# A change to a kernel

A Trainium2 kernel in raw Bass. Each change is traced through the code before it is run; then its result is given, and at the end why.

## The inputs

From the reference program:

~~~python
D_MODEL = 1024
BATCH = 1
SEQ = 512
DEPTH = 1
CHUNK = 64
Q_BLOCK = 128
PLE_DIM = 256
D_MIX = D_MODEL
D_ATTN = D_MIX // 2
D_CONV = D_MIX - D_ATTN
N_HEADS_A = 4
HEAD_DIM_V = D_ATTN // N_HEADS_A
HEAD_DIM_QK = HEAD_DIM_V // 2
CONV_WIDTH = 3
N_IN_PARTS = 8
D_IN = 4 * D_ATTN + 4 * D_CONV
EPS = 1e-6
SUBLN_EPS = 1e-5
N_META = 16
MLA_HEADS = 8
MLA_Q_RANK = 384
MLA_KV_RANK = 256
MLA_NOPE = 128
MLA_ROPE = 64
MLA_V = 128
ROPE_HALF = MLA_ROPE // 2
ROPE_THETA = 10000.0
GLA_HEADS = 4
GLA_DK = D_MODEL // 2
GLA_DV = D_MODEL
GLA_HK = GLA_DK // GLA_HEADS
GLA_HV = GLA_DV // GLA_HEADS
GLA_GATE_RANK = 16
GLA_TAU = 16.0
GLA_CHUNK = 16
PEER_HEADS = 8
PEER_NKEYS = 128
PEER_EXPERTS = PEER_NKEYS * PEER_NKEYS
PEER_QDIM = 256
PEER_HALF = PEER_QDIM // 2
PEER_TOPK = 16
PEER_BLOCK = 16
SPLITS = (MLA_Q_RANK, MLA_KV_RANK, MLA_ROPE, GLA_DK, GLA_DK, GLA_DV, GLA_GATE_RANK, GLA_DV, D_MODEL, D_MODEL)
_drawn_inputs = setup_inputs
def setup_inputs(seed=0):
    out = dict(first_inputs(seed))
    for name, value in second_inputs(seed + 1).items():
        if name != "x":
            out[name + "_2"] = value
    return out
def setup_inputs(seed=0):
    import zlib
    import numpy as np
    out = dict(_drawn_inputs(seed))
    spreads = {}
    factors = {'lambda_k1': 2.709,
     'lambda_q2': 2.903,
     'subln_gain': 3.712,
     'post_norm_gain': 2.822,
     'ple_norm_gain': 4.058,
     'norm_mix_2': 3.971,
     'mla_q_norm_2': 8.0,
     'mla_kv_norm_2': 8.0,
     'qn_nope_2': 8.0,
     'qn_pe_2': 8.0,
     'kn_nope_2': 8.0,
     'kn_pe_2': 8.0,
     'gla_b_a_2': 3.8,
     'gla_norm_2': 22.13,
     'norm_ffn_2': 25.768}
    for name, (base, spread) in spreads.items():
        noise = np.random.default_rng([zlib.crc32(name.encode()), seed]).standard_normal(out[name].shape)
        drawn = base * np.exp(spread * noise) if base else spread * noise
        out[name] = __import__('jax').numpy.asarray(drawn.astype(out[name].dtype))
    for name, factor in factors.items():
        out[name] = (out[name] * factor).astype(out[name].dtype)
    return out
~~~

## The kernel

This version passes the check below. Parts that the changes do not touch are left out, as marked.

~~~python
from contextlib import ExitStack
import numpy as np
import concourse.bass as bass
from concourse import mybir
F32 = mybir.dt.float32
BF16 = mybir.dt.bfloat16
F32R = mybir.dt.float32r
U32 = mybir.dt.uint32
ALU = mybir.AluOpType
ACT = mybir.ActivationFunctionType
AX_X = mybir.AxisListType.X
P = 128
D = 1024
KD = D // P
T = 512
TT = T // P
META = 16
TM = T + META
# ... lines 19 to 22 left out
SCALE_A = DQK ** -0.5
SLOPES = [2.0 ** (-8.0 * (h + 1) / HA) for h in range(HA)]
LAMBDA_INIT = 0.8 - 0.6
HM = 8
ROPE = 64
SCALE_M = (128 + ROPE) ** -0.5
# ... lines 29 to 31 left out
TAU = 16.0
# ... lines 33 to 38 left out
HALF = 64
# ... lines 40 to 56 left out
for _name, _n in (("ident", P), ("ones", P), ("heads64", P), ("rot", P), ("iota", P), ("dist", T),
                  ("levels", 8 * P), ("reset", TM), ("cos", TM), ("sin", TM)):
# ... lines 59 to 61 left out
VEC = {}
_at = 0
for _name, _n in (("pre", 8), ("mix", 8), ("subln", 1), ("conv", 12), ("post", 8), ("ple", 8), ("qnorm", 3),
                  ("kvnorm", 2), ("qn", 1), ("kn", 1), ("qp", 1), ("kp", 1), ("ba", 4), ("gnorm", 2),
                  ("ffn", 8), ("lam", 4), ("eps", 1), ("subeps", 1)):
# ... lines 67 to 70 left out
WEIGHTS = ([(name, 8, 256, True) for name in FRONT]
           + [(f"wo{m}", 8, 256, True) for m in range(4)] + [("ple", 2, 1024, False)]
           + [(f"pg{m}", 8, 256, True) for m in range(4)]
           + [("cq0", 8, 256, True), ("cq1", 8, 128, True), ("ckv0", 8, 128, True), ("ckv1", 8, 128, True),
              ("kpe0", 8, 128, True), ("uqn0", 3, 512, False), ("uqn1", 3, 512, False), ("uqp", 3, 512, False),
              ("ukv0", 2, 1024, False), ("ukv1", 2, 1024, False), ("gq0", 8, 256, True), ("gq1", 8, 256, True)]
# ... lines 77 to 82 left out
WSLOT = 2048
PIECE = 512
NW = 4
NU = 2
WN = {w[0]: n for n, w in enumerate(WEIGHTS)}
WAT = {}
_at = 0
for _name, _k, _n, _ in WEIGHTS:
    WAT[_name] = _at
    _at += _k * _n
SPLIT = [w[0] for w in WEIGHTS if w[3]]
UNITS_A = [(h, i) for h in range(HA) for i in range(TT)]
UNITS_M = [(h, i) for h in range(HM) for i in range(TT)]
SIDE_A = {u: (name[:-1], int(name[-1]))
# ... lines 97 to 103 stand in the diff
assert len(SIDE_M) == len(SIDES)
HALF_M = TM // 2
MF = slice(T - HALF_M, T + HALF_M)
EARLY, LATE = slice(0, ROPE), slice(P - ROPE, P)
def psum_jobs():
    jobs = [("lam",), ("ss", "n1")]
    jobs += [("q", 0), ("k", 0), ("turn",), ("v", 0)]
    jobs += [("S", 0), ("S", 1)]
    for u, (h, i) in enumerate(UNITS_A):
        if h and i == 0:
            jobs.append(("O", h - 1))
        if u in AHEAD_A:
            jobs.append(SIDE_A[u])
        jobs.append(("T", u))
        if u + 2 < len(UNITS_A):
            jobs.append(("S", u + 2))
        if u == 10:
            jobs.append(("ss", "sl0"))
        if u in SIDE_A and u not in AHEAD_A:
            jobs.append(SIDE_A[u])
    jobs.append(("O", HA - 1))
    jobs += [("wo", 0), ("ss", "sl1")]
    jobs += [("wo", m) for m in (1, 2, 3)] + [("ple", 0), ("ss", "post")] + [("ple", m) for m in (1, 2, 3)]
    jobs.append(("ss", "ple"))
# ... lines 128 to 146 stand in the diff
            jobs.append(("MO", h - 1))
        jobs.append(("MT", u))
        if u + 2 < len(UNITS_M):
            jobs.append(("MS", u + 2))
        if u in SIDE_M:
            jobs.append(SIDE_M[u])
    jobs.append(("MO", HM - 1))
    jobs.append(("z", 0))
    jobs += [("gv", 3, t) for t in range(1, TT + 1)]
    for h in range(HG):
        jobs += [("lev", h, 0), ("ta", h)] + [("lev", h, n) for n in (1, 2, 3)]
        if h + 1 < HG:
            jobs.append(("z", h + 1))
        jobs += [("lev", h, 4), ("lev", h, 5), ("oa", h), ("lev", h, 6), ("lev", h, 7), ("kd", h), ("st", h), ("go", h)]
    jobs.append(("gg", 0))
    jobs += [("ss", f"g{h}") for h in range(HG)]
# ... lines 163 to 166 left out
    jobs.append(("ss", "ffn"))
    jobs += [("pq", 0)]
    for h in range(HP):
        if h + 1 < HP:
            jobs.append(("pq", h + 1))
        jobs.append(("ps", h))
    return {key: n for n, key in enumerate(jobs)}
# ... lines 174 to 176 left out
def last_job(name):
    special = {"ple": ("ple", 3), "uqn0": ("uqn", 1), "uqn1": ("uqn", 3), "uqp": ("uqp", 1), "ukv0": ("kn", HM - 1),
               "ukv1": ("mv", TT)}
# ... lines 180 to 183 left out
NORMS = ([("n1", D, True), ("sl0", 128, False), ("sl1", 128, False), ("post", D, True), ("ple", D, True),
          ("mix", D, True), ("cq", 384, True), ("ckv", 256, False), ("kpe", 64, False)]
         + [(f"qn{m}", 128, False) for m in range(4)] + [(f"qp{m}", 64, False) for m in range(2)]
         + [(f"kn{h}", 128, False) for h in range(HM)] + [(f"g{h}", 256, False) for h in range(HG)]
         + [("ffn", D, True)])
NORM = {n[0]: k for k, n in enumerate(NORMS)}
def squared_count(name):
    return sum(n[1] != D for n in NORMS[:NORM[name] + 1])
BIG = [n[0] for n in NORMS if n[1] == D]
def build(nc, A):
    ctx = ExitStack()
    with ctx:
# ... lines 196 to 208 left out
        sqbuf = sb("sqbuf", [P, KD * TM])
        rt = sb("rt", [P, 2, 1056])
# ... lines 211 to 214 left out
        def C(name, a=0, b=None):
            at, n = CONST[name]
            return cst[:, at + a:at + (n if b is None else b)]
        def V(name, i=0):
            at, _ = VEC[name]
            return vec[:, at + i:at + i + 1]
        def view(start, *dims):
            n = int(np.prod(dims))
            assert start + n <= AREA, (start, dims)
            flat = area[:, start:start + n]
            if len(dims) == 1:
                return flat
            if len(dims) == 2:
                return flat.rearrange("p (a b) -> p a b", a=dims[0])
            return flat.rearrange("p (a b c) -> p a b c", a=dims[0], b=dims[1])
        def blocks(start, width=T):
            return area_parts[:, start:start + KD * width].rearrange("p (k t) -> p k t", k=KD)
        xs = resid[:, :, 0:T]
        hs = normed_x[:, :, 0:T]
        small_sq = [sqbuf[:, 0:1056], sqbuf[:, 1056:2112]]
        sq_hi = sqbuf[:, 2112:4224]
# ... lines 236 to 260 left out
        qn = view(0, HM, T)
        qp = view(4096, 4, T)
        kn = view(6144, HM, TM)
        mv = view(10368, TT, 1024)
# ... lines 265 to 267 left out
        ckv = view(17024, 2, TM)
# ... lines 269 to 272 left out
        kp = kp_wide[1]
        rot_tmp = view(19584, 1056)
# ... lines 275 to 365 left out
        squared = sem("squared")
        squares = sem("squares")
        rooted = sem("rooted")
        normed = sem("normed")
# ... lines 370 to 425 left out
        def pair(key):
            n = JOB[key] % NPAIR
            return ps[:, 2 * n:2 * n + 2, :]
        def flat(key):
            return pair(key).rearrange("p a b -> p (a b)")
        def when_filled(eng, key):
            eng.wait_ge(filled[JOB[key] % NPAIR], JOB[key] // NPAIR + 1)
        def when_emptied(eng, key):
            eng.wait_ge(emptied[JOB[key] % NPAIR], JOB[key] // NPAIR + 1)
        def fills(ins, key):
            ins.then_inc(filled[JOB[key] % NPAIR], 1)
        def empties(ins, key):
            ins.then_inc(emptied[JOB[key] % NPAIR], 1)
        def slot(ring, index, name):
            _, k, n, _ = WEIGHTS[WN[name]]
            return ring[:, index * WSLOT:index * WSLOT + k * n].rearrange("p (k n) -> p k n", k=k)
        def W(name):
            return slot(wring, WN[name] % NW, name)
        def W_parts(name):
            return slot(wparts, NW + SPLIT.index(name) % NU, name), slot(wparts, WN[name] % NW, name)
        def unit_scores(u):
            n = META + (UNITS_M[u][1] + 1) * P
# ... lines 448 to 454 stand in the diff
            at = 4 + 2 * (n % 2)
            return ps[:, at:at + 2, :].rearrange("p b (t n) -> p (b t) n", t=2)
        block = ctx.enter_context(nc.Block())
        @block.sync
        def _(sp):
            sp.dma_start(vec[:, :], A["vecs"]).then_inc(first_consts, 16)
            sp.dma_start(cst[:, 0:2 * P], A["consts"][:, 0:2 * P]).then_inc(first_consts, 16)
            for m in range(4):
                sp.dma_start(resid[:, 2 * m:2 * m + 2, 0:T], A["xT"][:, 2 * m:2 * m + 2, :]).then_inc(x_first[m], 16)
                part = slice(512 * m, 512 * m + 512)
                sp.dma_start(wring[:, part], A["weights"][:, part]).then_inc(w_first[m], 16)
            for g, (name, k, n, _) in enumerate(WEIGHTS):
                if g == 0:
                    continue
# ... lines 469 to 474 left out
                if name == "gq1":
                    sp.wait_ge(roped, 1)
                    sp.dma_start(kp_wide[0][EARLY, :], kp[LATE, :]).then_inc(kp_doubled, 16)
# ... lines 478 to 559 left out
        def _(pe):
            def claim(key):
                if JOB[key] >= NPAIR:
                    n = JOB[key] - NPAIR
                    pe.wait_ge(emptied[n % NPAIR], n // NPAIR + 1)
# ... lines 565 to 582 left out
            def split_arrived(name):
                pe.wait_ge(weights_split, SPLIT.index(name) + 1)
# ... lines 585 to 630 left out
            def tokens(key, name, tiles, src, k_tiles, col0, width):
                claim(key)
                arrived(name)
                out = flat(key)
                w = W(name)
                at = 0
                for t in tiles:
                    n = P if t < TT else META
                    t0 = META + t * P if t < TT else 0
                    for c in range(0, width, 512):
                        for k in range(k_tiles):
                            mm = pe.matmul(out[0:n, at:at + 512], src[:, k, t0:t0 + n],
                                           w[:, k, col0 + c:col0 + c + 512], start=(k == 0), stop=(k == k_tiles - 1))
                        at += 512
                fills(mm, key)
            def sums(name, ones, groups, width=T, rows=slice(0, P)):
                key = ("ss", name)
                claim(key)
                pe.wait_ge(squared, squared_count(name))
                sq = norm_sq(name)
                out = flat(key)
                base = MF.start if width == TM else 0
                for a, starts in enumerate(groups):
                    for at, src_at, w in pieces(width):
                        o = base + a * 512 + at
                        for n, c in enumerate(starts):
                            mm = pe.matmul(out[:, o:o + w], ones[rows, :], sq[rows, c + src_at:c + src_at + w],
                                           start=(n == 0), stop=(n == len(starts) - 1))
                fills(mm, key)
            def big_sums(name, width=T, pairs=range(4)):
# ... lines 661 to 663 left out
                sq = norm_sq(name)[:, 0:KD * width].rearrange("p (k t) -> p k t", k=KD)
                for m in pairs:
                    pe.wait_ge(squares, 4 * BIG.index(name) + m + 1)
# ... lines 667 to 672 left out
            ident, ones, heads64 = C("ident"), C("ones"), C("heads64")
# ... lines 674 to 715 left out
            def turn_root():
                claim(("turn",))
                pe.wait_ge(rooted, 1)
# ... lines 719 to 755 left out
            for u, (h, i) in enumerate(UNITS_A):
# ... lines 757 to 760 left out
                claim(("T", u))
# ... lines 762 to 764 left out
                fills(mm, ("T", u))
                if u + 2 < len(UNITS_A):
                    scores_a(u + 2)
                if u == 10:
                    sums("sl0", ones, [[0], [T]])
# ... lines 770 to 776 left out
            def mix_out(m, a, ks):
                key = ("wo", m)
                if a == 0 and ks[0] == 4:
                    claim(key)
# ... lines 781 to 787 left out
                if a == 1 and ks[-1] == 3:
                    fills(mm, key)
            conv_ks, head_ks = (4, 5, 6, 7), (0, 1, 2, 3)
            mix_out(0, 0, conv_ks)
            sums("sl1", ones, [[0], [T]])
# ... lines 793 to 810 left out
            def latent_query(c, pairs):
                key = ("cq", c)
                if pairs[0] == 0:
                    claim(key)
# ... lines 815 to 822 left out
                if pairs[-1] == 3:
                    fills(mm, key)
            big_sums("mix", TM, (0, 1, 2))
            latent_query(0, (0,))
            big_sums("mix", TM, (3,))
            latent_query(0, (1, 2, 3))
            latent_query(1, range(4))
            project_h(("ckv", 0), TM, ready=KD)
            sums("cq", ones, [[0, T, 2 * T]])
            project_h(("ckv", 1), TM)
            project_h(("kpe", 0), TM)
            sums("ckv", ones, [[0, TM]], TM)
            def rotate_key():
                claim(("rot", "kpe"))
                pe.wait_ge(normed, NORM["kpe"] + 1)
                rotated = flat(("rot", "kpe"))[:, MF]
                for at in (0, HALF_M):
                    mm = pe.matmul(rotated[:, at:at + HALF_M], C("rot")[LATE, :], kp[LATE, at:at + HALF_M],
                                   start=True, stop=True)
                fills(mm, ("rot", "kpe"))
            def project_part(name):
                kind, m = name[0:2], int(name[2:])
                if kind == "qn":
                    if m == 0:
                        pe.wait_ge(normed, NORM["cq"] + 1)
                    project(("uqn", m), f"uqn{m // 2}", (2 * (m % 2), 2 * (m % 2) + 1), cq, 3)
                elif kind == "qp":
                    project(("uqp", m), "uqp", (2 * m, 2 * m + 1), cq, 3)
                else:
                    if m == 0:
                        pe.wait_ge(normed, NORM["ckv"] + 1)
                    project(("kn", m), "ukv0", (m,), ckv, 2, TM)
            def sum_part(name):
                kind = name[0:2]
                if kind == "qn":
                    sums(name, ones, [[0], [T]])
                elif kind == "qp":
# ... lines 860 to 884 stand in the diff
                claim(key)
                if i == 0:
                    pe.wait_ge(normed, NORM[f"kn{h}"] + 1)
                if u == 0:
                    pe.wait_ge(roped, 3)
                    pe.wait_ge(kp_doubled, 16)
                out = unit_scores(u)
                nk = META + (i + 1) * P
                for at, n in ((0, HALF_M), (HALF_M, HALF_M)) if nk == TM else ((0, nk),):
                    pe.matmul(out[:, at:at + n], qn[:, h, i * P:(i + 1) * P], kn[:, h, at:at + n], start=True, stop=False)
                    mm = pe.matmul(out[:, at:at + n], qp[:, h // 2, i * P:(i + 1) * P], kp_wide[h % 2][:, at:at + n],
                                   start=False, stop=True)
                fills(mm, key)
            def side_m(key):
# ... lines 899 to 905 left out
            def outputs_m(h):
                key = ("MO", h)
                claim(key)
                when_emptied(pe, ("MT", TT * h + TT - 1))
                out = flat(key)[:, 0:T].rearrange("p (i t) -> p i t", i=TT)
                for b in range(TT):
                    pe.matmul(out[:, b:TT, :], mv[:, b, h * P:(h + 1) * P], mpt[:, b:TT, b, :],
                              start=(b == 0), stop=False)
                fills(pe.matmul(flat(key)[:, 0:T], mvm[0:META, h * P:(h + 1) * P], mptm[0:META, :],
# ... lines 915 to 917 left out
            for u, (h, i) in enumerate(UNITS_M):
                if h and i == 0:
                    outputs_m(h - 1)
                claim(("MT", u))
                pe.wait_ge(mprobs, u + 1)
                for b in range(i + 1):
                    pe.transpose(flat(("MT", u))[:, b * P:(b + 1) * P],
                                 mp[:, u % 3, META + b * P:META + (b + 1) * P], ident)
                fills(pe.transpose(flat(("MT", u))[0:META, 512:640], mp[:, u % 3, 0:META], ident), ("MT", u))
# ... lines 927 to 932 left out
            def decay_input(h):
                claim(("z", h))
                for a, n in ((0, T), (T, META)):
                    mm = pe.matmul(flat(("z", h))[:, a:a + n], wa2_sb[:, h * P:(h + 1) * P], gaT[0:16, a:a + n],
                                   start=True, stop=True)
                fills(mm, ("z", h))
            def level(h, n):
                key = ("lev", h, n)
                claim(key)
# ... lines 942 to 947 left out
                fills(mm, key)
            def gate_quarter(h, q):
                key = ("ta", h)
                m = q // 2
                if q == 0:
                    claim(key)
# ... lines 954 to 957 left out
                if q == 3:
                    fills(mm, key)
            def output_quarter(h, q):
                key = ("oa", h)
                m = q // 2
                if q == 0:
                    claim(key)
# ... lines 965 to 968 left out
                if q == 3:
                    fills(mm, key)
            when_emptied(pe, ("kpe", 0))
# ... lines 972 to 975 left out
            def decayed_keys(h):
                key = ("kd", h)
                claim(key)
# ... lines 979 to 981 left out
                fills(pe.transpose(flat(key)[0:META, 512:640], kl[0][:, T:TM], ident), key)
# ... lines 983 to 1144 left out
        def _(act):
# ... lines 1146 to 1153 left out
            def square(name, dst, src):
                k = NORM[name]
                back = 1 if (NORMS[k][2] or NORMS[k - 1][2]) else 2
                if k >= back:
                    when_filled(act, ("ss", NORMS[k - back][0]))
                act.activation(dst, src, ACT.Square).then_inc(squared, 1)
            def root(name, width, eps="eps"):
                k = NORM[name]
                if k >= 2:
                    act.wait_ge(normed, k - 1)
                when_filled(act, ("ss", name))
                r = rt[:, k % 2, 0:width]
                src = flat(("ss", name))[:, MF if width == TM and name != "mix" else slice(0, width)]
                empties(act.activation(r, src, ACT.Ln, bias=V(eps), scale=1.0 / NORMS[k][1]), ("ss", name))
                when_emptied(act, ("ss", name))
                act.activation(r, r, ACT.Exp, scale=-0.5).then_inc(rooted, 1)
            def square_two(name, m, src, width=T):
# ... lines 1171 to 1173 left out
                dst = sqbuf[:, 0:KD * width].rearrange("p (k t) -> p k t", k=KD)[:, 2 * m:2 * m + 2, :]
                act.activation(dst, src, ACT.Square).then_inc(squares, 1)
# ... lines 1176 to 1194 left out
            def round_h(turn, name, width):
                for k in range(KD):
                    if k < KD - 1:
                        act.wait_ge(norm_part, (KD - 1) * turn + k + 1)
                    else:
                        act.wait_ge(normed, NORM[name] + 1)
                    act.activation(h_upper[:, k, 0:width], normed_x[:, k, 0:width], ACT.Copy).then_inc(h_rounded_k, 1)
# ... lines 1202 to 1210 left out
            for t in range(TT):
                ins = act.activation(v_tok[:, t, 0:256], flat(("v", 0))[:, t * 256:t * 256 + 256], ACT.Copy,
                                     scale=small[:, 312 + t:313 + t])
            empties(ins, ("v", 0))
            def exps_a(u):
# ... lines 1216 to 1219 left out
                for m in range(2):
                    e = act.activation(probs[:, u % 3, m, 0:nk], probs[:, u % 3, m, 0:nk], ACT.Exp,
                                       bias=st[:, 2 + m:3 + m], scale=SCALE_A, accum_out=st[:, 4 + m:5 + m])
                e.then_inc(exp_done, 1)
            def round_pair(n, parts, k, src):
                act.wait_ge(pair_made, n + 1)
                act.activation(parts[0][:, k:k + 2, :], src[:, k:k + 2, :], ACT.Copy).then_inc(pair_rounded, 1)
            def copy_a(h):
                copy_out(("O", h), mixin[:, h, :], flat(("O", h))[:, 0:T])
            def square_heads(n):
                square(f"sl{n}", small_sq[NORM[f"sl{n}"] % 2][:, 0:1024].rearrange("p (a b) -> p a b", a=2),
# ... lines 1231 to 1233 left out
            for u, (h, i) in enumerate(UNITS_A):
# ... lines 1235 to 1241 left out
                if u == 10:
                    root("sl0", 1024, "subeps")
# ... lines 1244 to 1267 left out
            root("sl1", 1024, "subeps")
# ... lines 1269 to 1273 left out
            root("post", T)
# ... lines 1275 to 1280 left out
            root("ple", T)
            for m in range(4):
                copy_out(("pg", m), sgT[:, 2 * m:2 * m + 2, :], pair(("pg", m)), ACT.Sigmoid)
                act.wait_ge(x2_ready, m + 1)
                square_two("mix", m, resid[:, 2 * m:2 * m + 2, :], TM)
                round_gained(1, m, X2_PARTS, x2_gained)
            root("mix", TM)
            act.wait_ge(x2_stored, 64)
            round_h(1, "mix", TM)
            when_filled(act, ("ss", "mix"))
            when_emptied(act, ("cq", 0))
            act.activation(sqbuf[:, 0:2 * T].rearrange("p (a b) -> p a b", a=2), cq[:, 0:2, :], ACT.Square)
            when_emptied(act, ("cq", 1))
            square("cq", sqbuf[:, 2 * T:3 * T], cq[:, 2, :])
            def copy_tm(key, dst, rows=slice(0, P)):
                when_filled(act, key)
                act.activation(dst[rows, 0:META], flat(key)[rows, MF.start + T:MF.stop], ACT.Copy)
                empties(act.activation(dst[rows, META:TM], flat(key)[rows, MF.start:MF.start + T], ACT.Copy), key)
            copy_tm(("ckv", 0), ckv[:, 0, :])
            root("cq", T)
            copy_tm(("ckv", 1), ckv[:, 1, :])
            when_emptied(act, ("ckv", 1))
            square("ckv", norm_sq("ckv")[:, 0:2 * TM].rearrange("p (k t) -> p k t", k=2), ckv)
            when_filled(act, ("kpe", 0))
            act.activation(gaT[0:16, :], flat(("kpe", 0))[0:16, MF], ACT.Copy)
            copy_tm(("kpe", 0), kp, LATE)
            when_emptied(act, ("kpe", 0))
            square("kpe", norm_sq("kpe")[LATE, 0:TM], kp[LATE, :])
            root("ckv", TM)
            root("kpe", TM)
# ... lines 1311 to 1326 stand in the diff
                st = small[:, 64 + 8 * (u % 3):72 + 8 * (u % 3)]
                act.wait_ge(neg_max, u + 1)
                if u >= 3:
                    when_filled(act, ("MT", u - 3))
                empties(act.activation(mp[:, u % 3, 0:n], unit_scores(u), ACT.Exp, bias=st[:, 1:2],
                                       scale=SCALE_M, accum_out=st[:, 2:3]), ("MS", u))
            def copy_m(h):
                copy_out(("MO", h), ya[:, h, :], flat(("MO", h))[:, 0:T])
            def copy_gv(g, t):
                key = ("gv", g, t)
                cols = slice(256 * g, 256 * g + 256)
                if t < TT:
                    copy_out(key, gv[:, t, cols], flat(key)[:, 0:256])
                else:
                    copy_out(key, gvm[0:META, cols], flat(key)[0:META, 0:256])
            exps_m(0)
            exps_m(1)
            for u, (h, i) in enumerate(UNITS_M):
# ... lines 1345 to 1348 left out
                act.activation(mptm[0:META, i * P:(i + 1) * P], flat(key)[0:META, 512:640], ACT.Copy)
                empties(act.activation(mpt[:, i, 0:i + 1, :], flat(key)[:, 0:(i + 1) * P].rearrange(
                    "p (b t) -> p b t", b=i + 1), ACT.Copy), key)
                if u in SIDE_M:
                    key = SIDE_M[u]
                    g, m = key[0:2]
                    if g == "gq":
                        copy_out(key, gq[:, 2 * m + key[2], :], flat(key)[:, 0:T], scale=HK ** -0.5)
                    elif g == "gk":
                        copy_out(key, gk[:, m, :], flat(key)[:, MF])
# ... lines 1359 to 1363 left out
            def decay_terms(h):
# ... lines 1365 to 1371 left out
                act.activation(la, flat(key)[:, 0:TM], ACT.Identity, bias=V("ba", h))
                empties(act.activation(b, flat(key)[:, 0:TM], ACT.Abs, bias=V("ba", h)), key)
                when_emptied(act, key)
                link(act.activation(b, b, ACT.Exp, scale=-1.0))
                act.activation(b, b, ACT.Ln, bias=C("ones", 0, 1)).then_inc(zbias, 1)
# ... lines 1377 to 1381 left out
            for h in range(HG):
                b = bc[h % 2]
                for n, s in enumerate(LEVELS):
                    act.wait_ge(level_diff, 7 * h + n + 1)
                    w = wl[(n + 1) % 2].rearrange("p (b x s) -> p b x s", x=2, s=s)
                    act.activation(w[:, :, 0, :], w[:, :, 0, :], ACT.Exp, scale=-1 / TAU)
                    act.activation(w[:, :, 1, :], w[:, :, 1, :], ACT.Exp, scale=1 / TAU).then_inc(level_exp, 1)
                    if n == 0 and h:
                        copy_go(h - 1)
                    if n == 2:
# ... lines 1392 to 1394 left out
                        act.activation(qb, b[:, 0:T], ACT.Exp, scale=1 / TAU)
                        act.activation(dec[:, 0:TT], b[:, 0:T].rearrange("p (c t) -> p c t", t=P)[:, :, P - 1], ACT.Exp,
                                       scale=1 / TAU).then_inc(decays, 1)
                    if n == 3:
# ... lines 1399 to 1401 left out
                        empties(act.activation(gate_a[:, h % 2, :, :], pair(("ta", h)), ACT.Tanh, scale=0.5), ("ta", h))
# ... lines 1403 to 1405 left out
                act.activation(kl[0], kl[0], ACT.Exp, scale=1 / TAU).then_inc(kd_exp, 1)
# ... lines 1407 to 1410 left out
                act.activation(kdt[0:META, TT, :], flat(key)[0:META, 512:640], ACT.Copy)
                empties(act.activation(kdt[:, 0:TT, :].rearrange("p a b -> p (a b)"), flat(key)[:, 0:T], ACT.Copy), key)
            copy_go(HG - 1)
            when_emptied(act, ("go", HG - 1))
            def square_head(h):
                square(f"g{h}", norm_sq(f"g{h}")[:, 0:1024].rearrange("p (a b) -> p a b", a=2),
# ... lines 1417 to 1499 left out
            for g in range(BEFORE):
# ... lines 1501 to 1503 left out
                if g == BEFORE - 3:
                    act.wait_ge(soft_diff, 1)
                    act.activation(ent[:, :, 2, :], ent[:, :, 2, :], ACT.Exp).then_inc(soft_exp, 1)
# ... lines 1507 to 1539 left out
        def _(dve):
# ... lines 1541 to 1545 left out
            def inverse(name, width):
                dve.wait_ge(rooted, NORM[name] + 1)
                return rt[:, NORM[name] % 2, 0:width]
            def scale_by(dst, src, gain, r, last=None):
                ins = dve.scalar_tensor_tensor(dst, src, gain, r, ALU.mult, ALU.mult)
                if last:
                    ins.then_inc(normed, 1)
            def big_norm(name, gain, dst, src, width=T):
# ... lines 1554 to 1556 left out
                dve.wait_ge(normed, NORM[name] + 1)
# ... lines 1558 to 1579 left out
            def split_norm(turn, name, gain, width, between={}):
# ... lines 1581 to 1585 left out
                for k in range(KD):
                    ins = dve.scalar_tensor_tensor(normed_x[:, k, 0:width], resid[:, k, 0:width], V(gain, k), r,
                                                   ALU.mult, ALU.mult)
                    ins.then_inc(norm_part if k < KD - 1 else normed, 1)
# ... lines 1590 to 1599 left out
            def stats_a(u):
# ... lines 1601 to 1605 left out
                for m in range(2):
                    ins = dve.scalar_tensor_tensor(probs[:, u % 3, m, 0:nk], C("dist", T - nk, T), -SLOPES[h] / SCALE_A,
# ... lines 1608 to 1628 left out
            def conv_part(m):
                for a in (2 * m, 2 * m + 1):
                    dst = mixin[:, 4 + a, :]
                    link(dve.tensor_scalar(dst, gT[:, a, 0:T], V("conv", a), None, ALU.mult))
                    link(dve.scalar_tensor_tensor(dst, gT[:, a, 1:T + 1], V("conv", 4 + a), dst, ALU.mult, ALU.add))
                    link(dve.scalar_tensor_tensor(dst, gT[:, a, 2:T + 2], V("conv", 8 + a), dst, ALU.mult, ALU.add))
            def scale_heads(n):
                r = inverse(f"sl{n}", 1024).rearrange("p (a b) -> p a b", a=2)
                mx = mixin[:, 2 * n:2 * n + 2, :]
                scale_by(mx, mx, V("subln"), r, True)
            def gate_heads(n):
                mx = mixin[:, 2 * n:2 * n + 2, :]
                dve.wait_ge(normed, NORM[f"sl{n}"] + 1)
# ... lines 1642 to 1648 left out
            for u in range(len(UNITS_A)):
# ... lines 1650 to 1653 left out
                if u in SIDE_A:
                    g, m = SIDE_A[u]
                    if g == "u":
                        when_filled(dve, (g, m))
                        when_emptied(dve, ("c", m))
                        empties(dve.tensor_tensor(gT[:, 2 * m:2 * m + 2, 2:T + 2], cT[:, 2 * m:2 * m + 2, :],
# ... lines 1660 to 1663 left out
                    if g == "b":
# ... lines 1665 to 1667 left out
                        empties(dve.tensor_tensor(sz, sz, pair((g, m)), ALU.mult), (g, m))
# ... lines 1669 to 1693 left out
            for m in range(4):
# ... lines 1695 to 1700 left out
                gain(m, xs, "mix", x2_gained)
                split_gained(1, m, X2_PARTS, x2_gained)
            def scale_latent(c):
                r = rt[:, NORM["mix"] % 2, 0:T]
                when_filled(dve, ("cq", c))
                if c == 0:
                    ins = dve.tensor_tensor(cq[:, 0:2, :], pair(("cq", 0)), r.unsqueeze(1).to_broadcast([P, 2, T]),
                                            ALU.mult)
                else:
                    ins = dve.tensor_tensor(cq[:, 2, :], flat(("cq", 1))[:, 0:T], r, ALU.mult)
                empties(ins, ("cq", c))
            split_norm(1, "mix", "mix", TM, {3: lambda: scale_latent(0), 6: lambda: scale_latent(1)})
            when_emptied(dve, ("cq", 1))
            dve.memset(kp_wide[0][LATE, :], 0.0)
            dve.memset(kp_wide[1][EARLY, :], 0.0)
            r = inverse("cq", T)
            for k in range(3):
                scale_by(cq[:, k, :], cq[:, k, :], V("qnorm", k), r, k == 2)
            r = inverse("ckv", TM)
            for k in range(2):
                scale_by(ckv[:, k, :], ckv[:, k, :], V("kvnorm", k), r, k == 1)
            scale_by(kp[LATE, :], kp[LATE, :], V("kp")[LATE, :], inverse("kpe", TM)[LATE, :], True)
            def rope(n, key, dst, turned, cos, sin, tmp):
                if n:
                    dve.wait_ge(roped, n)
                when_filled(dve, key)
                empties(dve.tensor_tensor(tmp, turned, sin, ALU.mult), key)
                link(dve.tensor_tensor(dst, dst, cos, ALU.mult))
                when_emptied(dve, key)
                dve.tensor_tensor(dst, dst, tmp, ALU.add).then_inc(roped, 1)
# ... lines 1731 to 1737 stand in the diff
                        r[:, 0:1024].rearrange("p (a b) -> p a b", a=2))
            def copy_part(name):
# ... lines 1740 to 1746 stand in the diff
                key = ("mv", t)
                when_filled(dve, key)
                if t < TT:
# ... lines 1750 to 1770 stand in the diff
                st = small[:, 64 + 8 * (u % 3):72 + 8 * (u % 3)]
                key = ("MS", u)
                when_filled(dve, key)
                link(dve.memset(unit_scores(u)[0:CHUNK, META + nk - CHUNK:META + nk], NEG))
                link(dve.tensor_reduce(st[:, 0:1], unit_scores(u), AX_X, ALU.max))
                dve.tensor_scalar(st[:, 1:2], st[:, 0:1], -SCALE_M, None, ALU.mult).then_inc(neg_max, 1)
            stats_m(0)
            stats_m(1)
            def probs_m(u):
                n = (UNITS_M[u][1] + 1) * P + META
                st = small[:, 64 + 8 * (u % 3):72 + 8 * (u % 3)]
                when_emptied(dve, ("MS", u))
                link(dve.reciprocal(st[:, 3:4], st[:, 2:3]))
                dve.tensor_scalar(mp[:, u % 3, 0:n], mp[:, u % 3, 0:n], st[:, 3:4], None, ALU.mult).then_inc(mprobs, 1)
# ... lines 1785 to 1790 left out
            def level_difference(h, n):
                s = LEVELS[n - 1]
                b = bc[h % 2][:, 0:T].rearrange("p (b x) -> p b x", x=2 * s)
                mid = b[:, :, s - 1:s].to_broadcast([P, T // (2 * s), 2 * s])
# ... lines 1795 to 1797 left out
            def mask(n):
                return C("levels", n * P, (n + 1) * P).unsqueeze(1).to_broadcast([P, TT, P])
            def choose(h, n):
                key = ("lev", h, n)
                when_filled(dve, key)
                src = flat(key)[:, 0:T].rearrange("p (c t) -> p c t", c=TT)
                if n == 0:
                    if h:
                        when_filled(dve, ("go", h - 1))
                    empties(dve.tensor_tensor(att, src, mask(0), ALU.mult), key)
                else:
                    when_emptied(dve, ("lev", h, n - 1))
                    empties(dve.copy_predicated(att, mask(n).bitcast(U32), src), key)
            when_emptied(dve, ("gk", HG - 1))
            def cumulate(h):
# ... lines 1813 to 1815 left out
                dve.tensor_tensor_scan(b, C("reset"), la, 0.0, ALU.mult, ALU.add).then_inc(cumulated, 1)
# ... lines 1817 to 1824 left out
            for h in range(HG):
# ... lines 1826 to 1843 left out
                dve.tensor_tensor(kl[0][:, 0:T].rearrange("p (c t) -> p c t", c=TT),
                                  b4[:, :, P - 1:P].to_broadcast([P, TT, P]), b4, ALU.subtract)
                dve.tensor_tensor(kl[0][:, T:TM], b[:, TM - 1:TM].to_broadcast([P, META]), b[:, T:TM],
# ... lines 1847 to 1854 left out
                empties(dve.scalar_tensor_tensor(mixT[:, 2 * h:2 * h + 2, :], gate_a[:, h % 2, :, :], 1.0, pair(("oa", h)),
# ... lines 1856 to 1861 left out
                for c in range(1, TT):
                    ins = dve.scalar_tensor_tensor(state[:, c, :], state[:, c - 1, :], dec[:, c - 1:c],
# ... lines 1864 to 1866 left out
                empties(ins, key)
            for h in range(HG):
                r = inverse(f"g{h}", T)
                for e in range(2):
                    scale_by(oT[:, 2 * h + e, :], oT[:, 2 * h + e, :], V("gnorm", e), r, e == 1)
            dve.wait_ge(normed, NORM[f"g{HG - 1}"] + 1)
# ... lines 1873 to 1902 left out
            for k in range(KD):
                ins = dve.scalar_tensor_tensor(hs[:, k, :], xs[:, k, :], V("ffn", k), r, ALU.mult, ALU.mult)
# ... lines 1905 to 1933 left out
            for h in range(HP):
# ... lines 1935 to 1942 left out
                for lo, hi, at, n in ((0, 4, 0, TOPK), (4, TOPK, CA, 4)):
                    ins = dve.tensor_tensor(cand[:, :, at:at + (hi - lo) * n].rearrange("p t (a b) -> p t a b", b=n),
# ... lines 1945 to 1949 left out
                ins = dve.tensor_tensor(ent[:, :, 2, heads], best, best[:, :, 0:1].to_broadcast([P, TT, TOPK]),
# ... lines 1951 to 1976 left out
            for t in range(TT):
                e3 = ent[:, t, 2, :].rearrange("p (h k) -> p h k", h=HP)
                ins = dve.tensor_tensor(e3, e3, bsum[:, t, :].unsqueeze(2).to_broadcast([P, HP, TOPK]), ALU.mult)
            ins.then_inc(entries, 1)
            def one_hots(n):
                q = n % 4
                tokens = slice(4 * n, 4 * n + 4)
# ... lines 1984 to 1995 left out
            def add_quad(n):
# ... lines 1997 to 1999 left out
                dst = stage[:, piece % 2, :].rearrange("p (j t) -> p t j", t=HALF)
# ... lines 2001 to 2004 left out
            def split_u(g, piece):
# ... lines 2006 to 2009 left out
                ins = dve.tensor_tensor(u_hl[g % 2][1][:, k, :], u_raw3[g % 2][:, k, :], u_hl[g % 2][0][:, k, :],
# ... lines 2011 to 2056 left out
        def _(pool):
            pool.wait_ge(first_consts, 32)
            def split_group(i):
                name = SPLIT[i]
                g = WN[name]
                _, k, n, _ = WEIGHTS[g]
# ... lines 2063 to 2075 left out
                for d in parts:
                    ins = nc.gpsimd.tensor_tensor(low[:, d, :], W(name)[:, d, :], up[:, d, :], ALU.subtract)
                ins.then_inc(weights_split, 1)
            def lower_first(i):
                name = SPLIT[i]
                up, low = W_parts(name)
                for m in range(4):
# ... lines 2083 to 2089 left out
                    ins = nc.gpsimd.tensor_tensor(low[:, k, :], W(name)[:, k, :], up[:, k, :], ALU.subtract)
# ... lines 2091 to 2097 left out
            def weigh_places(h):
                i4 = topi.rearrange("p (t a) k -> p t a k", a=2)
                for a in range(2):
                    pool.wait_ge(places_hot, 2 * h + a + 1)
                    places = hot_places[a].rearrange("p (t k) n -> p t k n", t=TT)
                    nc.gpsimd.tensor_tensor(places, places, i4[:, :, a, :].unsqueeze(2)
                                            .to_broadcast([P, TT, TOPK, TOPK]), ALU.mult).then_inc(places_weighed, 1)
            def split_u(g):
                pool.wait_ge(u_rounded, g + 1)
                for k in range(KD):
                    ins = nc.gpsimd.tensor_tensor(u_hl[g % 2][1][:, k, :], u_raw3[g % 2][:, k, :],
# ... lines 2109 to 2125 left out
def tables():
# ... lines 2127 to 2134 left out
    rot = np.zeros((P, P), np.float32)
# ... lines 2136 to 2159 left out
def kernel(**inputs):
# ... lines 2161 to 2191 left out
    part = {}
    def cut(name, m, width=256):
# ... lines 2194 to 2230 left out
    A, ins = {}, {}
# ... lines 2232 to 2241 left out
~~~

## The check

Each version is built for the chip and then run in the instruction-level simulator with its race detector on. The run must end, and the outputs must be finite and agree with the reference within bounds. A version can fail by a data race, a semaphore race, a deadlock, NaN or inf, wrong values, a read of memory that it has not written, or a refusal by the build. The simulator fills memory that was never written with NaN and refuses most reads of bytes that still belong to an earlier tile.

## Change 1, to the kernel above

~~~diff
--- before.py
+++ after.py
@@ -97,7 +97,10 @@
           for u, name in zip((0, 1, 2, 3, 4, 5, 6, 7, 8, 9, 11, 13, 15), FRONT[3:])}
 AHEAD_A = (0, 11, 13, 15)
 PARTS = [f"qn{m}" for m in range(4)] + [f"qp{m}" for m in range(2)] + [f"kn{h}" for h in range(HM)]
-VALUES_AT = {f"kn{t + 2}": t for t in range(TT + 1)}
+PART_GROUPS = [PARTS[n:n + 2] for n in range(0, len(PARTS), 2)]
+ROTATE_AT = 4
+VALUES_AT = {4: 0, 5: 1, 6: 2}
+LAST_VALUES = (3, 4)
 SIDES = ([("gq", m, a) for m in (0, 1) for a in (0, 1)] + [("gk", h) for h in range(HG)]
          + [("gv", g, t) for g in range(3) for t in range(TT + 1)] + [("gv", 3, 0)])
 SIDE_M = dict(zip([u for u in range(len(UNITS_M)) if UNITS_M[u][1]], SIDES))
@@ -128,19 +131,21 @@
     jobs += [("pg", m) for m in range(4)]
     jobs.append(("ss", "mix"))
     jobs += [("cq", 0), ("cq", 1), ("ckv", 0), ("ss", "cq"), ("ckv", 1), ("kpe", 0), ("ss", "ckv")]
-    for n, name in enumerate(PARTS):
-        jobs.append(({"qn": "uqn", "qp": "uqp", "kn": "kn"}[name[0:2]], int(name[2:])))
-        if n == 0:
-            jobs.append(("ss", "kpe"))
-        if n >= 1:
-            jobs.append(("ss", PARTS[n - 1]))
-        if n == 1:
+    for g, names in enumerate(PART_GROUPS):
+        for name in names:
+            jobs.append(({"qn": "uqn", "qp": "uqp", "kn": "kn"}[name[0:2]], int(name[2:])))
+            if name == PARTS[0]:
+                jobs.append(("ss", "kpe"))
+        if g:
+            jobs += [("ss", name) for name in PART_GROUPS[g - 1]]
+        if g == 1:
             jobs.append(("rot", "kpe"))
-        if n >= 3 and PARTS[n - 3][0:2] == "qp":
-            jobs.append(("rot", int(PARTS[n - 3][2:])))
-        if name in VALUES_AT:
-            jobs.append(("mv", VALUES_AT[name]))
-    jobs.append(("ss", PARTS[-1]))
+        if g == ROTATE_AT:
+            jobs += [("rot", 0), ("rot", 1)]
+        if g in VALUES_AT:
+            jobs.append(("mv", VALUES_AT[g]))
+    jobs += [("ss", name) for name in PART_GROUPS[-1]]
+    jobs += [("mv", t) for t in LAST_VALUES]
     jobs += [("MS", 0), ("MS", 1)]
     for u, (h, i) in enumerate(UNITS_M):
         if h and i == 0:
@@ -448,7 +453,11 @@
             return flat(("MS", u))[:, MF] if n == TM else flat(("MS", u))[:, 0:n]
         def part_job(name):
             return {"qn": "uqn", "qp": "uqp", "kn": "kn"}[name[0:2]], int(name[2:])
+        part_sq = [sqbuf[:, 1056:2112], sqbuf[:, 0:1056], sqbuf[:, 2112:3168], sqbuf[:, 3168:4224]]
+        part_rt = [rt[:, 0, :], rt[:, 1, :], view(21376, 1056), view(22432, 1056)]
         def norm_sq(name):
+            if name in PARTS:
+                return part_sq[PARTS.index(name) % 4]
             k = NORM[name]
             return sqbuf if NORMS[k][2] else small_sq[k % 2]
         def spread_out(n):
@@ -860,25 +869,32 @@
                     sums(name, heads64, [[0], [T]])
                 else:
                     sums(name, ones, [[0]], TM)
-            for n, name in enumerate(PARTS):
-                project_part(name)
-                if n == 0:
-                    sums("kpe", heads64, [[0]], TM, LATE)
-                if n >= 1:
-                    sum_part(PARTS[n - 1])
-                if n == 1:
+            def rotate_queries(m):
+                key = ("rot", m)
+                claim(key)
+                pe.wait_ge(normed, NORM[f"qp{m}"] + 1)
+                for a in range(2):
+                    mm = pe.matmul(pair(key)[:, a, :], C("rot"), qp[:, 2 * m + a, :], start=True, stop=True)
+                fills(mm, key)
+            for g, names in enumerate(PART_GROUPS):
+                for name in names:
+                    project_part(name)
+                    if name == PARTS[0]:
+                        sums("kpe", heads64, [[0]], TM, LATE)
+                if g:
+                    for name in PART_GROUPS[g - 1]:
+                        sum_part(name)
+                if g == 1:
                     rotate_key()
-                if n >= 3 and PARTS[n - 3][0:2] == "qp":
-                    m = int(PARTS[n - 3][2:])
-                    claim(("rot", m))
-                    pe.wait_ge(normed, NORM[f"qp{m}"] + 1)
-                    for a in range(2):
-                        mm = pe.matmul(pair(("rot", m))[:, a, :], C("rot"), qp[:, 2 * m + a, :], start=True, stop=True)
-                    fills(mm, ("rot", m))
-                if name in VALUES_AT:
-                    t = VALUES_AT[name]
-                    tokens(("mv", t), "ukv1", (t,), ckv, 2, 0, 1024)
-            sum_part(PARTS[-1])
+                if g == ROTATE_AT:
+                    rotate_queries(0)
+                    rotate_queries(1)
+                if g in VALUES_AT:
+                    tokens(("mv", VALUES_AT[g]), "ukv1", (VALUES_AT[g],), ckv, 2, 0, 1024)
+            for name in PART_GROUPS[-1]:
+                sum_part(name)
+            for t in LAST_VALUES:
+                tokens(("mv", t), "ukv1", (t,), ckv, 2, 0, 1024)
             def scores_m(u):
                 h, i = UNITS_M[u]
                 key = ("MS", u)
@@ -1311,16 +1327,35 @@
             def square_part(name):
                 key = part_job(name)
                 sq = norm_sq(name)
+                n = PARTS.index(name)
+                when_filled(act, ("ss", PARTS[n - 4] if n >= 4 else ("ckv", "kpe", "mix", "mix")[n]))
                 when_filled(act, key)
                 if name[0:2] == "kn":
-                    square(name, sq[:, 0:TM], flat(key)[:, MF])
+                    ins = act.activation(sq[:, 0:TM], flat(key)[:, MF], ACT.Square)
                 else:
-                    square(name, sq[:, 0:1024].rearrange("p (a b) -> p a b", a=2), pair(key))
-            for n, name in enumerate(PARTS):
-                square_part(name)
-                if n >= 1:
-                    root(PARTS[n - 1], TM if PARTS[n - 1][0:2] == "kn" else 1024)
-            root(PARTS[-1], TM)
+                    ins = act.activation(sq[:, 0:1024].rearrange("p (a b) -> p a b", a=2), pair(key), ACT.Square)
+                ins.then_inc(squared, 1)
+            def roots(names):
+                for name in names:
+                    n = PARTS.index(name)
+                    key = ("ss", name)
+                    width = TM if name[0:2] == "kn" else 1024
+                    act.wait_ge(normed, NORM[PARTS[n - 4] if n >= 4 else "kpe"] + 1)
+                    when_filled(act, key)
+                    src = flat(key)[:, MF] if width == TM else flat(key)
+                    empties(act.activation(part_rt[n % 4][:, 0:width], src, ACT.Ln, bias=V("eps"),
+                                           scale=1.0 / NORMS[NORM[name]][1]), key)
+                for name in names:
+                    n = PARTS.index(name)
+                    r = part_rt[n % 4][:, 0:TM if name[0:2] == "kn" else 1024]
+                    when_emptied(act, ("ss", name))
+                    act.activation(r, r, ACT.Exp, scale=-0.5).then_inc(rooted, 1)
+            for g, names in enumerate(PART_GROUPS):
+                for name in names:
+                    square_part(name)
+                if g:
+                    roots(PART_GROUPS[g - 1])
+            roots(PART_GROUPS[-1])
             def exps_m(u):
                 h, i = UNITS_M[u]
                 n = (i + 1) * P + META
@@ -1731,7 +1766,7 @@
             def part(name):
                 kind, m = name[0:2], int(name[2:])
                 key = part_job(name)
-                r = rt[:, NORM[name] % 2, :]
+                r = part_rt[PARTS.index(name) % 4]
                 if kind == "kn":
                     return kn[:, m, :], flat(key)[:, MF], r[:, 0:TM]
                 return ((qn if kind == "qn" else qp)[:, 2 * m:2 * m + 2, :], pair(key),
@@ -1740,7 +1775,8 @@
                 dst, src, _ = part(name)
                 dve.wait_ge(squared, squared_count(name))
                 empties(dve.tensor_copy(dst, src), part_job(name))
-            copy_part(PARTS[0])
+            for name in PART_GROUPS[0]:
+                copy_part(name)
             rope(0, ("rot", "kpe"), kp[LATE, :], flat(("rot", "kpe"))[LATE, MF], C("cos")[LATE, :], C("sin")[LATE, :],
                  rot_tmp[LATE, 0:TM])
             def copy_values(t):
@@ -1750,21 +1786,28 @@
                     empties(dve.tensor_copy(mv[:, t, :], flat(key)), key)
                 else:
                     empties(dve.tensor_copy(mvm[0:META, :], flat(key)[0:META, :]), key)
-            for n, name in enumerate(PARTS):
-                if name in VALUES_AT:
-                    copy_values(VALUES_AT[name])
-                if n + 1 < len(PARTS):
-                    copy_part(PARTS[n + 1])
-                dst, _, r = part(name)
-                inverse(name, TM)
-                when_emptied(dve, part_job(name))
-                scale_by(dst, dst, V(name[0:2]), r, True)
-                if n >= 2 and PARTS[n - 2][0:2] == "qp":
-                    b = int(PARTS[n - 2][2:])
-                    rope(b + 1, ("rot", b), qp[:, 2 * b:2 * b + 2, :], pair(("rot", b)),
-                         C("cos", META, TM).unsqueeze(1).to_broadcast([P, 2, T]),
-                         C("sin", META, TM).unsqueeze(1).to_broadcast([P, 2, T]),
-                         rot_tmp[:, 0:1024].rearrange("p (a b) -> p a b", a=2))
+            def scale_parts(names):
+                for name in names:
+                    dst, _, r = part(name)
+                    dve.wait_ge(rooted, NORM[name] + 1)
+                    when_emptied(dve, part_job(name))
+                    scale_by(dst, dst, V(name[0:2]), r, True)
+            for g, names in enumerate(PART_GROUPS):
+                if g in VALUES_AT:
+                    copy_values(VALUES_AT[g])
+                if g + 1 < len(PART_GROUPS):
+                    for name in PART_GROUPS[g + 1]:
+                        copy_part(name)
+                else:
+                    copy_values(LAST_VALUES[0])
+                scale_parts(names)
+                if g == ROTATE_AT - 1:
+                    for b in range(2):
+                        rope(b + 1, ("rot", b), qp[:, 2 * b:2 * b + 2, :], pair(("rot", b)),
+                             C("cos", META, TM).unsqueeze(1).to_broadcast([P, 2, T]),
+                             C("sin", META, TM).unsqueeze(1).to_broadcast([P, 2, T]),
+                             rot_tmp[:, 0:1024].rearrange("p (a b) -> p a b", a=2))
+            copy_values(LAST_VALUES[1])
             def stats_m(u):
                 h, i = UNITS_M[u]
                 nk = (i + 1) * P
~~~

### Trace

1. The diff, hunk by hunk.
- Constants: `PART_GROUPS` cuts the 14 names of `PARTS` into seven pairs; `ROTATE_AT = 4`, `VALUES_AT` is keyed by group, `LAST_VALUES = (3, 4)`.
- `psum_jobs`: new job order, hence new PSUM pair numbers `JOB % NPAIR` and new `filled`/`emptied` counts.
- `part_sq`, `part_rt`, `norm_sq`: four square buffers in `sqbuf`, four root buffers (two in `rt`, two at `view(21376, 1056)` and `view(22432, 1056)`).
- PE: loop by groups, `rotate_queries`, values at groups 4, 5, 6 and at the end.
- ACT: `square_part` with its own waits, `roots` by group.
- DVE: `part` takes `part_rt`; two `copy_part` calls come before the key's `rope`; `scale_parts` by group; ropes at group 3.

2. Job order by hand. Groups are g0 = qn0, qn1; g1 = qn2, qn3; g2 = qp0, qp1; g3 = kn0, kn1; and so on. Counting from the first part job:
- g0: 0 `uqn0`, 1 `ss kpe`, 2 `uqn1`.
- g1: 3 `uqn2`, 4 `uqn3`, 5 `ss qn0`, 6 `ss qn1`, 7 `rot kpe`.
- g2: 8 `uqp0`, 9 `uqp1`, 10 `ss qn2`, 11 `ss qn3`.
- g3: 12 `kn0`, 13 `kn1`, 14 `ss qp0`, 15 `ss qp1`.
- g4: 16 `kn2`, 17 `kn3`, 18 `ss kn0`, 19 `ss kn1`, 20 `rot 0`, 21 `rot 1`, 22 `mv 0`.
- The end: 33 `ss kn6`, 34 `ss kn7`, 35 `mv 3`, 36 `mv 4`, 37 `MS 0`.

Does PE issue in that order? Its loop is `project_part` over the names, `sums("kpe", ...)` after qn0, then `sum_part` of the earlier group, then `rotate_key()` at `g == 1`. It matches, so the counts agree with the numbering.

3. How many pairs are there? The line defining `NPAIR` is left out. `pair` returns `ps[:, 2 * n:2 * n + 2, :]`, and [P, 2, T] of fp32 with T = 512 is two banks of 2 KiB. The Trainium skill's page "PSUM — Partial Sum Buffer" gives 8 banks per partition, so `NPAIR` is at most 4. `claim` waits `pe.wait_ge(emptied[n % NPAIR], n // NPAIR + 1)` for `n = JOB[key] - NPAIR`: with 4 pairs, job j waits until job j − 4 is emptied.

4. First claims, with 4 pairs.
- Job 4, `uqn3`, needs job 0 emptied: `empties(dve.tensor_copy(dst, src), part_job(name))` in `copy_part("qn0")`, the first part copy on DVE.
- Job 5, `ss qn0`, needs `ss kpe` emptied: ACT's `root("kpe", TM)`, which precedes the group loop.
- Job 6, `ss qn1`, needs `uqn1` emptied: `copy_part("qn1")`, the second copy on DVE.

Do those copies get their `squared`? ACT's g0 trip squares qn0 and qn1, waiting on `("ss","ckv")` and `("ss","kpe")`, jobs already filled by PE. Yes, these three claims are met.

5. Job 7, `rot kpe`. It claims the pair of job 3, `uqn2`. Who empties `uqn2`? The key is `part_job("qn2")`, and the only printed emptier is `copy_part("qn2")` on DVE; `square_part` reads the pair on ACT and increments only `squared`. Where does that copy stand on DVE? The new order is:
- `for name in PART_GROUPS[0]: copy_part(name)`, that is qn0 and qn1;
- `rope(0, ("rot", "kpe"), kp[LATE, :], ...)`;
- group loop, g = 0: `for name in PART_GROUPS[g + 1]: copy_part(name)`, that is qn2 and qn3.

So the copy of qn2 is behind the key's rope. The rope begins (n = 0, so no `roped` wait) with `when_filled(dve, key)`, a wait for job 7. Job 7 is filled by `fills(mm, ("rot", "kpe"))` after `claim(("rot", "kpe"))`, which waits for job 3 to be emptied. PE waits for DVE's copy of qn2, and DVE waits for PE's rotation ahead of that copy.

6. Can anything get round this cycle? The waits stand on each engine's own instruction stream, and the copy is a later DVE instruction; the page "PSUM — Partial Sum Buffer" describes VectorE's queue as strict FIFO. ACT cannot help: after squaring qn2 and qn3 it takes `roots` of qn0 and qn1, whose `empties` goes to jobs 5 and 6. With `NPAIR` at 3, job 7 would claim job 4, `uqn3`, also copied after the rope; at 2, job 5 would already claim job 3. Every possible count closes the cycle.

The removed order is a useful contrast: `uqn0`, `ss kpe`, `uqn1`, `ss qn0`, `rot kpe` put the rotation at place 4, claiming `uqn0`, which is copied before the rope. The regrouping moved it three places on while only one more copy was moved ahead of the rope.

7. Could another fault be met before the hang? Square buffers: qn0 writes `sqbuf[:, 1056:2112]`, where ckv's squares lie (NORM index 7, odd); it waits for `ss ckv`, and cq's sums precede that on PE, whose matmuls complete in program order. qn1 writes `sqbuf[:, 0:1056]`, kpe's place (index 8), after `ss kpe`. qn2 and qn3 write 2112 onwards after `ss mix`. These are ordered.

8. Root buffers before the hang: qn0 and qn1 use `rt[:, 0, :]` and `rt[:, 1, :]`, last read by kpe's and ckv's scaling; `act.wait_ge(normed, NORM["kpe"] + 1)` covers both, as DVE scales ckv before kpe. The views at 21376 and 22432 belong to qn2 and qn3, whose roots need jobs 10 and 11, behind the stuck job 7, so they are never written.

9. Could the build refuse first? `view` asserts `start + n <= AREA`, and 22432 + 1056 = 23488. `AREA` and the other tenants are in lines left out, so this cannot be closed either way; nothing printed says it fails. The new operands keep the shapes and engines of the old ones.

10. The later places, briefly. `mv 4` uses META rows in both `tokens` and `copy_values`. `last_job` keeps valid keys, with `("kn", HM - 1)` and `("mv", TT)` still last for their weights. The kp DMA for `kp_wide[0]` waits on `roped` 1 and is held up by the same cycle.

11. Weighing. The cycle between PE's claim of the key rotation and DVE's rope placed before the copy of qn2 exists on every schedule and stops the run before any output is complete. The unseen `AREA` is the only thing that could come earlier, and no printed line supports a refusal. The forecast is a deadlock at `rot kpe`.

Verdict before the run: it deadlocks (chance of passing: 3 in 100).

### Result

The version deadlocked.

~~~text
DeadlockException: Deadlock detected!
simulate(): machine quiescent with 8 timeline(s) still parked — deadlock:
  Core 0: PE waits for ACT, ACT waits for PE.
  Core 0: PE is stuck at I-2499 (EventSemaphore, just before kernel.py:849): emptied2 (Sem124) is 20 and must be >= 21. ACT I-13404 (Activation, kernel.py:1346) would add 1, but comes 7 instructions after I-13395, where ACT is stuck; 56 more instructions would add to it.
  Core 0: ACT is stuck at I-13395 (Activation, kernel.py:1336): filled3 (Sem121) is 21 and must be >= 22. PE I-2509 (Matmult, kernel.py:589) would add 1, but comes 9 instructions after I-2499, where PE is stuck; 55 more instructions would add to it.
  Core 0: PL is stuck at I-20049 (EventSemaphore, just before kernel.py:2116): w_in0 (Sem101) is 144 and must be >= 160. SP I-147 (DMACopy, kernel.py:490) would add 16, but comes 1 instruction after I-145, where SP is stuck; 10 more instructions would add to it.
  Core 0: DVE is stuck at I-16365 (TensorTensor, kernel.py:1762): filled2 (Sem120) is 21 and must be >= 22. PE I-2501 (Matmult, kernel.py:849) would add 1, but comes 2 instructions after I-2499, where PE is stuck; 55 more instructions would add to it.
  Core 0: SP is stuck at I-145 (DMACopy, kernel.py:486): roped (Sem151) is 0 and must be >= 1. DVE I-16369 (TensorTensor, kernel.py:1765) would add 1, but comes 3 instructions after I-16365, where DVE is stuck; 2 more instructions would add to it.
~~~

## Trying a fix

Step 5 found it: PE lacks `emptied2` 21, owed by DVE's `copy_part("qn2")`, while DVE's rope wants `filled2` 22. The rope must follow that copy. ACT at `filled3` 22 wants `uqp0`, behind `rotate_key()`; SP and PL only follow. Moving the rope keeps the groups.

~~~diff
--- before.py
+++ after.py
@@ -1778,6 +1778,4 @@
             for name in PART_GROUPS[0]:
                 copy_part(name)
-            rope(0, ("rot", "kpe"), kp[LATE, :], flat(("rot", "kpe"))[LATE, MF], C("cos")[LATE, :], C("sin")[LATE, :],
-                 rot_tmp[LATE, 0:TM])
             def copy_values(t):
                 key = ("mv", t)
@@ -1801,4 +1799,7 @@
                 else:
                     copy_values(LAST_VALUES[0])
+                if g == 0:
+                    rope(0, ("rot", "kpe"), kp[LATE, :], flat(("rot", "kpe"))[LATE, MF], C("cos")[LATE, :],
+                         C("sin")[LATE, :], rot_tmp[LATE, 0:TM])
                 scale_parts(names)
                 if g == ROTATE_AT - 1:
~~~

The copies of qn2 and qn3 need only `uqn2` and `uqn3`, filled before the rotation, and squares that ACT takes before it needs `uqp0`. With four pairs, each later claim, up to `MS 0` claiming `ss kn6`, finds its emptier ahead of any wait on the claiming job. The risk left is hidden tenancy: the root views at 21376 and 22432 may overlap live data named in lines left out. The check should pass. Chance of passing: 85 in 100.

The patched version passed the check.

The run confirms that the wait cycle is gone and that nothing it hid fails the check; the patched version was not run on a chip. It cures the fault. The key's rope now stands behind the copies of qn2 and qn3, so DVE can no longer run it ahead of them; the groups, the four root buffers and the job order stay. The root views, a risk guessed from left-out lines, raised no failure.

## Why change 1 failed

The rule is in the code: `claim` waits until the previous job of its PSUM pair is emptied, so the engine that empties that job has to do so before its own wait on the claiming job, or on anything that comes only after that job. Before the change the rotation claimed the pair of `uqn0`, already copied when DVE reached the same early rope. The report's first lines pair PE with ACT because they name an ACT increment of `emptied2`, but line 1346 is the `empties` in `roots`, which here empties the later job `ss qn3`; the 21st increment is owed by DVE's copy of qn2. The Trainium skill's page "Debugging Trainium Hangs" lists an unsatisfiable set of semaphore waits as a cause of hangs, so a chip would hang too (not run).

The trace in hindsight. Step 5 decided it. Step 2's place 7, step 3's limit of four pairs and step 5's pair of jobs all fit the printed counts: jobs 82 and 86 on one of four pairs.

Step 9 left the space open because `AREA` is not printed; the run reached the simulator, so no refusal came first. Step 10's held-up DMA is confirmed by SP parked on `roped`. Steps 7 and 8 named no second fault, and the patched version met none.

To carry over. When jobs in a rotating PSUM ring are regrouped, recompute which earlier job each claim must see emptied, and check that the engine emptying it does so before any wait of its own that can be met only after the claim, such as a wait on the claiming job.
